# A change to a kernel

A Trainium2 kernel in raw Bass. Each change is traced through the code before it is run; then its result is given, and at the end why.

## The inputs

From the reference program:

~~~python
D_MODEL = 2048
BATCH = 1
SEQ = 256
DEPTH = 1
CHUNK = 64
N_BRANCH = 4
BRANCH_WIDTH = D_MODEL // 2
POOL_WIDTH = BRANCH_WIDTH
POOL_WINDOWS = (2, 4, 8, 16)
POOL_GROUP = POOL_WIDTH // len(POOL_WINDOWS)
SSD_INNER = BRANCH_WIDTH
SSD_HEADDIM = 64
SSD_HEADS = SSD_INNER // SSD_HEADDIM
SSD_STATE = 128
SSD_GROUPS = 4
SSD_HPG = SSD_HEADS // SSD_GROUPS
SSD_CONV = 4
SSD_CONV_DIM = SSD_INNER + 2 * SSD_GROUPS * SSD_STATE
SSD_NORM_GROUPS = SSD_GROUPS
HGRN_KDIM = 128
HGRN_HEADS = BRANCH_WIDTH // HGRN_KDIM
HGRN_VDIM = BRANCH_WIDTH // HGRN_HEADS
HGRN_KEY_WIDTH = HGRN_HEADS * HGRN_KDIM
HGRN_VAL_WIDTH = HGRN_HEADS * HGRN_VDIM
MEM_TOKENS = 256
MEM_HEADS = 4
MEM_WIDTH = BRANCH_WIDTH
MEM_HEAD_DIM = MEM_WIDTH // MEM_HEADS
IN_SPLITS = (POOL_WIDTH, SSD_INNER, SSD_CONV_DIM, SSD_HEADS,
             HGRN_KEY_WIDTH, HGRN_KEY_WIDTH, HGRN_VAL_WIDTH, HGRN_VAL_WIDTH,
             MEM_WIDTH, N_BRANCH * D_MODEL)
IN_COLS = sum(IN_SPLITS)
N_EXPERTS = 64
~~~

The reference program's inputs, by name, type and shape:

~~~text
x: float32 [1, 256, 2048]
mem: float32 [1, 256, 2048]
w_in: float32 [1, 2048, 17424]
conv_w: float32 [1, 4, 2048]
conv_b: float32 [1, 2048]
dt_bias: float32 [1, 16]
a_log: float32 [1, 16]
d_skip: float32 [1, 16]
ssd_norm: float32 [1, 1024]
pool_w: float32 [1, 4, 256, 256]
pool_scale: float32 [1, 1024]
hgrn_lb: float32 [1, 1024]
hgrn_norm: float32 [1, 128]
w_mem_kv: float32 [1, 2048, 2048]
w_branch: float32 [1, 4, 1024, 2048]
w_o: float32 [1, 2048, 2048]
ln1_g: float32 [1, 2048]
ln1_b: float32 [1, 2048]
w_router: float32 [1, 2048, 64]
router_bias: float32 [1, 64]
w_exp_gate: float32 [1, 64, 2048, 256]
w_exp_up: float32 [1, 64, 2048, 256]
w_exp_down: float32 [1, 64, 256, 2048]
w_sh_gate: float32 [1, 2048, 256]
w_sh_up: float32 [1, 2048, 256]
w_sh_down: float32 [1, 256, 2048]
ln2_g: float32 [1, 2048]
ln2_b: float32 [1, 2048]
~~~

## The kernel

This version passes the check below. Parts that the changes do not touch are left out, as marked.

~~~python
import concourse.bass as bass
from concourse import mybir
from concourse.alu_op_type import AluOpType as ALU
f32 = mybir.dt.float32
f32r = mybir.dt.float32r
i32 = mybir.dt.int32
u8 = mybir.dt.uint8
ACT = mybir.ActivationFunctionType
AX = mybir.AxisListType
P = 128
D = 2048
S = 256
TT = S // P
KT = D // P
PARTS = 4
UK, UC = 8, 256
# ... lines 17 to 19 left out
DBLK = D // UC
UM = 12
WC = 512
WK = 4
WBLK = D // WC
UW = 24
OUT_ORDER = ((0, 0), (0, 1), (0, 2), (1, 0), (1, 1), (1, 2), (0, 3), (1, 3),
             (2, 0), (2, 1), (2, 2), (2, 3), (3, 0), (3, 1), (3, 2), (3, 3))
N_X = 4
N_KV = 16
N_P0 = N_X + N_KV
N_M0 = N_P0 + PARTS * UP
N_O0 = N_M0 + DBLK * UM
# ... lines 33 to 38 stand in the diff
TOPK, GROUPS, TOPG = 8, 8, 4
PAIRS = E // 2
CAP = 64
ROUTED_SCALE = 2.5
MASK_SCORE = -1e4
FE = 256
# ... lines 45 to 50 left out
def build_trunk(nc, units, params, hnorm, wdt, dtb, alog, poolm, poolw, xtok, lnp, wrt, rbias, wgu, wd, out):
    base = 16512
    def at(name, kb, shape, dt=f32):
        return nc.alloc_sbuf_tensor_at(name, shape, dt, offset=base + int(kb * 1024))
    xhi = at("xhi", 0, [P, KT, S], f32r)
    xlo = at("xlo", 16, [P, KT, S], f32r)
    raw = [at(f"raw{s}", 32 + 8 * s, [P, UK * UC]) for s in range(RAW)]
    whi = [at(f"whi{s}", 56 + 8 * s, [P, UK * UC], f32r) for s in range(SPLIT)]
    wlo = [at(f"wlo{s}", 72 + 8 * s, [P, UK * UC], f32r) for s in range(SPLIT)]
    ident = at("ident", 88, [P, P])
    later = at("later", 88.5, [P, P])
    upto = at("upto", 89, [P, P])
    before = at("before", 89.5, [P, P])
    ones = at("ones", 90, [P, P])
# ... lines 65 to 104 left out
    up = tmp("up", [P, 4, 3 + S])
# ... lines 106 to 124 left out
    ghi = at("merged_hi", 112, [P, KT, S], f32r)
    glo = at("merged_lo", 128, [P, KT, S], f32r)
    sig = at("sig", 192, [P, 2, TT, WC])
    macc = at("macc", 200, [P, TT, WC])
    mtmp = at("mtmp", 204, [P, WC])
    htok = at("h", 144, [P, TT, D])
    lng = [at("ln1_gain", 96, [P, D]), at("ln2_gain", 0, [P, D])]
    lnb = [at("ln1_bias", 104, [P, D]), at("ln2_bias", 8, [P, D])]
    bns = at("bns", 204, [P, TT, 4, 6])
# ... lines 134 to 162 stand in the diff
    wgt = at("wgt", 206.25, [P, TT, EP])
    slots = at("slots", 94.75, [P, CAP])
# ... lines 165 to 171 stand in the diff
    pick = at("pick", 200, [P, TT, 4, CAP], f32r)
    pickw = at("pickw", 202, [P, TT, 2, CAP])
    pickT = at("pickT", 203, [P, TT, P], f32r)
    eth = at("eth", 90.5, [P, FE])
    eact = at("eact", 91.5, [P, FE])
    eactT = at("eactT", 92.5, [P, 2, P])
    pickwT = at("pickwT", 93.5, [P, TT * P])
    wslot = at("wslot", 207.5, [P, 1])
    bank = [nc.alloc_psum_tensor(f"bank{b}", [P, 512], f32) for b in range(8)]
    def sem(name):
        return nc.alloc_semaphore(name)
    raw_full = [sem(f"raw_full{s}") for s in range(RAW)]
    hi_done, lo_done, unit_used = sem("hi_done"), sem("lo_done"), sem("unit_used")
    par_in, const_ok, dt_in = sem("par_in"), sem("const_ok"), sem("dt_in")
    mem_read = sem("mem_read")
    lb_e, lb_x = sem("lb_ready"), sem("lb_exp")
# ... lines 188 to 193 left out
    def dense(pe, n, u, out_bank, act_hi, act_lo, kofs, first, last, tokens_stationary):
        hi, lo = whi[u % SPLIT], wlo[u % SPLIT]
        pe.wait_ge(lo_done, n + 1)
        m = None
        for t in range(2):
            for k in range(UK):
                wh, wl = (w[:, k * UC:(k + 1) * UC] for w in (hi, lo))
                xh, xl = act_hi[:, kofs + k, :], act_lo[:, kofs + k, :]
                for j, (w, x) in enumerate(((wh, xh), (wh, xl), (wl, xh))):
                    if tokens_stationary:
                        lhsT, rhs = x[:, t * P:(t + 1) * P], w
                    else:
                        lhsT, rhs = w[:, t * P:(t + 1) * P], x
                    m = nc.tensor.matmul(out_bank[:, t * UC:(t + 1) * UC], lhsT, rhs,
                                         start=first and t == 0 and k == 0 and j == 0,
                                         stop=last and k == UK - 1 and j == 2, skip_group_check=True)
        m.then_inc(unit_used, 1)
        return m
    def dense_wide(pe, n, u, banks, act_hi, act_lo, kofs, first, last):
        hi, lo = whi[u % SPLIT], wlo[u % SPLIT]
        pe.wait_ge(lo_done, n + 1)
        m = None
        for t in range(TT):
            for k in range(WK):
                wh, wl = (w[:, k * WC:(k + 1) * WC] for w in (hi, lo))
                xh, xl = (x[:, kofs + k, t * P:(t + 1) * P] for x in (act_hi, act_lo))
                for j, (x, w) in enumerate(((xh, wh), (xh, wl), (xl, wh))):
                    m = nc.tensor.matmul(banks[t][:, :], x, w, start=first and k == 0 and j == 0,
                                         stop=last and k == WK - 1 and j == 2)
        m.then_inc(unit_used, 1)
        return m
    names = ("u_ok pmix_in pw_in dp_ps dp_ok yp_ps yp_ok qm_ok vm_ok sc_ps nmx_ok p_ok pn_ok pt_ps pt_ok cx_ps cx_ok "
             "f_exp kk_ok qt_ok lev_ps lev_ok lev_k x_ps x_ok vh_ok gt_ok gs_ok o_ps osq_ok oss_ps ovar_ok osd_ok yh_ok "
             "up_ok cv_ok tc_ok xc_ok xtp_ps xt_ok cb_ps cb_ok ta_ok dec_ps dec_ok g_ok y_ps tz_ok y1_ok ysq_ok "
             "yss_ps yvar_ok ysd_ok ys_ok vch").split()
    s = {n: sem("part_" + n) for n in names}
    dt_ps, dt_e, dt_l, dt_a, dt_w = sem("dt_ps"), sem("dt_e"), sem("dt_l"), sem("dt_a"), sem("dt_w")
    upz = sem("up_zeroed")
# ... lines 232 to 239 stand in the diff
         "gu_free wslot_ok y_split pick_ok pickw_ok ga_ps xg_act xg_dve gu_ps th_ok a_ok ch at_ps at_ok pt_ps pt_ok y_ps y_ok "
         "sc_ps acc_ok zero round_end out_ok g2 d_free".split()}
    gu_full = [sem(f"expert_gu_full{c}") for c in range(4)]
    d_full = [sem(f"expert_d_full{c}") for c in range(2)]
    VC = 35
    def unit_wait(i, per, b, u):
        assert per % RAW == 0
        return (i * (per // RAW) + (b + u) // RAW + 1) * 16
# ... lines 248 to 250 left out
    def _(sp):
        for u in range(RAW):
            sp.dma_start(raw[u][:, :], units[u]).then_inc(raw_full[u], 16)
        sp.dma_start(wdt_raw[:, :], wdt).then_inc(dt_in, 16)
        sp.dma_start(par[:, :, :], params).then_inc(par_in, 16)
        sp.dma_start(hnw[:, 0:1], hnorm).then_inc(par_in, 16)
        sp.dma_start(dtbias[:, :], dtb).then_inc(par_in, 16)
        sp.dma_start(aneg[:, :], alog).then_inc(par_in, 16)
        with sp.Fori(1, N_UNITS // RAW) as r:
            for u in range(RAW):
                sp.wait_ge(hi_done, r * RAW + (u + 1 - RAW))
                sp.wait_ge(lo_done, r * RAW + (u + 1 - RAW))
                sp.dma_start(raw[u][:, :], units[r * RAW + u]).then_inc(raw_full[u], 16)
        def load_down(pair, it):
# ... lines 265 to 279 stand in the diff
        with sp.If(n_rounds > 1):
            with sp.Fori(1, n_rounds) as b:
                with sp.Fori(0, PAIRS) as pair:
                    load_pair(b * PAIRS + pair, pair)
        sp.wait_ge(ex["gu_free"], n_rounds * (4 * PAIRS) + START)
        sp.dma_start(lng[1][:, :], lnp[2].partition_broadcast(P)).then_inc(ex["g2"], 16)
        sp.dma_start(lnb[1][:, :], lnp[3].partition_broadcast(P)).then_inc(ex["g2"], 16)
        for t in range(TT):
            for c in range(2):
                sp.wait_ge(og["scaled_ok"], 4 * TT + t * 4 + c * 2 + 2)
                sl = slice(c * 1024, (c + 1) * 1024)
                sp.dma_start(out[t * P:(t + 1) * P, sl], acc[t][:, sl]).then_inc(ex["out_ok"], 16)
        sp.wait_ge(ex["out_ok"], 32 * TT)
# ... lines 293 to 297 left out
    def _(pool):
# ... lines 299 to 326 left out
        with pool.Fori(0, PARTS) as p:
            pool.wait_ge(s["cx_ps"], p + START)
            pool.wait_ge(mem_read, NH)
            pool.wait_ge(unit_used, 2 * NH)
            nc.gpsimd.tensor_copy(vm[:, :, :], vmem[:, :, bass.ts(p, UC)]).then_inc(s["vm_ok"], 1)
        for i, n in enumerate((0, 2, 3)):
# ... lines 333 to 343 left out
            nc.gpsimd.tensor_tensor(ylo[n][:, :, :], yT[:, n, :, :], yhi[n][:, :, :].bitcast(f32), ALU.subtract)\
                .then_inc(mg["y_lo"], 1)
        pool.dma_start(rbias_t[:, :], rbias.partition_broadcast(P)).then_inc(og["w_in"], 16)
        pool.wait_ge(unit_used, N_M0 + (WBLK - 1) * UW + 12 - N_X)
        for t in range(TT):
            pool.dma_start(htok[:, t, :], xtok[t * P:(t + 1) * P, :]).then_inc(og["x_in"], 16)
        pool.wait_ge(mg["block_ok"], 2 * WBLK + START)
        pool.wait_ge(unit_used, N_O0 - N_X)
# ... lines 352 to 362 stand in the diff
            pe.wait_ge(dt_w, 2)
            pe.wait_ge(lo_done, len(FIRST))
            for t in range(TT):
                for k in range(KT):
                    sl = slice(t * P, (t + 1) * P)
                    nc.tensor.matmul(bank[7][:, 32 * t:32 * t + 32], xhi[:, k, sl],
                                     wdt_st[:, k, :, :].rearrange("p a h -> p (a h)"), start=k == 0, stop=False,
                                     skip_group_check=True)
# ... lines 371 to 386 left out
        def part(p, last_part):
# ... lines 388 to 416 left out
            def level(l):
# ... lines 418 to 421 left out
                for h in range(2):
                    if l < LEVELS - 1:
                        for t in range(TT):
                            sl = slice(t * P, (t + 1) * P)
# ... lines 426 to 561 left out
        def merge_turn(b):
            pe.wait_ge(mg["sum_ok"], b + 1)
            for i in range(2):
# ... lines 565 to 568 left out
                m.then_inc(mg["tr_ps"], 1)
# ... lines 570 to 574 left out
        for u, (c, kc) in enumerate(OUT_ORDER):
            banks = (bank[0:2], bank[2:4], bank[4:6], bank[0:2])[c]
            if u == 0:
                pe.wait_ge(mg["gate_ok"], 8 * WBLK + START)
            if u == 3:
                merge_turn(WBLK - 1)
                pe.wait_ge(mg["mul_ok"], 8 * WBLK + START)
# ... lines 582 to 619 stand in the diff
                    b = bank[2 + i % 5]
                    if i >= 5:
                        pe.wait_ge(sh["acc_ok"], i - 4)
                    for f in range(2):
                        sl = slice(f * 1024 + c * 512, f * 1024 + (c + 1) * 512)
                        for jj, (a, w) in enumerate(((shi, whi), (slo, whi), (shi, wlo))):
# ... lines 626 to 638 stand in the diff
        pe.wait_ge(sh["acc_ok"], 8)
        n_rounds = pe.value_load(rounds[0:1, 0:1], min_val=1, max_val=4)
        with pe.Fori(0, n_rounds) as b:
            pe.wait_ge(tk["lo_ok"], TT)
            def gather_block(i, j, before):
                pe.wait_ge(ex[("xg_act", "xg_dve")[j % 2]], b * (2 * PAIRS + 4) + before + START)
                for k in range(2):
                    o = bank[j % 2][:, k * Q4:(k + 1) * Q4]
                    sl = slice((2 * i + k) * P, (2 * i + k + 1) * P)
                    for t in range(TT):
                        for x, h in enumerate((tok_hi, tok_lo)):
                            mi = nc.tensor.matmul(o, h[:, t, sl], pick[:, t, :, :].rearrange("p j s -> p (j s)"),
                                                  start=t == 0 and x == 0, stop=t == TT - 1 and x == 1)
                mi.then_inc(ex["ga_ps"], 1)
            def scatter(i, chunks):
                for j in chunks:
                    t, c = j // 4, j % 4
                    pe.wait_ge(ex["acc_ok"], b * (8 * PAIRS + 8) + i * 8 + max(0, j - 1) + START)
                    for x, y in enumerate((yehi, yelo)):
                        mi = nc.tensor.matmul(bank[6 + c % 2][:, :], pickT[:, t, :], y[:, c * 512:(c + 1) * 512],
                                              start=x == 0, stop=x == 1)
                    mi.then_inc(ex["sc_ps"], 1)
# ... lines 661 to 663 left out
            with pe.Fori(0, PAIRS // 4) as four:
                for u in range(4):
# ... lines 666 to 672 left out
                    for c in range(4):
                        pe.wait_ge(gu_full[c], it * 16 + 16)
                        for k in range(4):
                            for j in range(2):
                                mi = nc.tensor.matmul(bank[3][CAP * j:CAP * j + CAP, :],
# ... lines 678 to 689 left out
                    for f in range(2):
                        mi = nc.tensor.transpose(bank[2][:, f * P:(f + 1) * P], eact[:, f * P:(f + 1) * P], ident[:, :])
# ... lines 692 to 696 left out
                    for t in range(TT):
                        mi = nc.tensor.transpose(bank[2][:, S + t * P:S + (t + 1) * P],
# ... lines 699 to 719 left out
    def _(act):
        for n, what in enumerate(FIRST):
# ... lines 722 to 730 left out
        def hi(n, u, count):
            act.wait_ge(raw_full[u % RAW], count)
            act.wait_ge(unit_used, n - N_X - SPLIT + 1)
            nc.scalar.activation(whi[u % SPLIT][:, :], raw[u % RAW][:, :], ACT.Copy).then_inc(hi_done, 1)
# ... lines 735 to 850 left out
        nc.scalar.activation(yhi[1][:, :, :], yT[:, 1, :, :], ACT.Copy).then_inc(mg["y1_hi"], 1)
        with act.Fori(0, WBLK) as b:
            for u in range(4, UW + 5):
                if u > 4:
                    hi(b * UW + (N_M0 + u), N_M0 + u, unit_wait(b, UW, N_M0, u))
                if u in (5, 11, 17, 23):
                    n = u // 6
                    act.wait_ge(unit_used, b * UW + (N_M0 + 6 * n + 4 - N_X))
# ... lines 859 to 862 left out
                if u == UW + 4:
                    act.wait_ge(mg["y_lo"], 3)
                    act.wait_ge(mg["y1_lo"], 1)
                    for i in range(2):
                        act.wait_ge(mg["tr_ps"], b * 2 + (i + 1))
                        nc.scalar.activation(ghi[:, bass.ds(b * 4 + 2 * i, 2), :],
# ... lines 869 to 912 stand in the diff
            def gathered(buf, i, before):
                act.wait_ge(ex["ga_ps"], b * (4 * PAIRS + 8) + before + 1 + START)
                nc.scalar.activation(xg[buf][:, 2 * i:2 * i + 2, :], bank[0][:, :].rearrange("p (k s) -> p k s", k=2),
                                     ACT.Copy).then_inc(ex["xg_act"], 1)
            for j in range(0, 8, 2):
                gathered(0, j, j)
            with act.Fori(0, PAIRS // 4) as four:
                for u in range(4):
# ... lines 921 to 924 left out
                    nc.scalar.activation(eth[:, :], bank[3][:, 0:FE], ACT.Tanh, scale=0.5).then_inc(ex["th_ok"], 1)
# ... lines 926 to 937 left out
                    for c in range(4):
                        act.wait_ge(ex["y_ps"], it * 4 + (c + 1) + START)
                        nc.scalar.activation(yehi[:, c * 512:(c + 1) * 512], bank[(4, 5, 0, 1)[c]][:, :], ACT.Copy,
                                             scale=wslot[:, :]).then_inc(ex["y_ok"], 1)
        norm_part(1)
    @block.vector
    def _(dve):
        V = nc.vector
        def lo(u, n, dst=None, src_hi=None):
            dve.wait_ge(hi_done, n + 1)
            V.tensor_tensor(wlo[u % SPLIT][:, :], raw[u % RAW][:, :], whi[u % SPLIT][:, :].bitcast(f32),
                            ALU.subtract).then_inc(lo_done, 1)
        for n, what in enumerate(FIRST):
# ... lines 951 to 954 left out
            else:
                h, l, j = what
                sl = slice(UK * j, UK * j + UK)
# ... lines 958 to 1192 left out
        with dve.Fori(0, WBLK) as b:
            c = [0]
            def mstep(ins):
                c[0] += 1
                ins.then_inc(mg["ch"], 1)
                dve.wait_ge(mg["ch"], b * 5 + c[0])
            for u in range(4, UW + 5):
                if u > 4:
                    lo(N_M0 + u, b * UW + (N_M0 + u))
                if u in (7, 13, 19, 25):
                    n = u // 6 - 1
                    dve.wait_ge(unit_used, b * UW + (N_M0 + 6 * n + 6 - N_X))
                    for t in range(TT):
                        dve.wait_ge(mg["gate_ok"], b * 8 + (2 * n + t + 1) + START)
                        dst = macc[:, t, :] if n == 0 else mtmp[:, :]
# ... lines 1208 to 1210 left out
                        if n > 0:
                            ins = V.tensor_tensor(macc[:, t, :], macc[:, t, :], mtmp[:, :], ALU.add)
                            if n == 3 and t == TT - 1:
                                ins.then_inc(mg["sum_ok"], 1)
                                dve.wait_ge(mg["sum_ok"], b + 1)
                            else:
                                mstep(ins)
                if u == UW + 4:
                    for i in range(2):
                        dve.wait_ge(mg["hi_ok"], b * 2 + (i + 1))
                        ks = bass.ds(b * 4 + 2 * i, 2)
                        V.scalar_tensor_tensor(glo[:, ks, :], bank[6 + i][:, :].rearrange("p (k t) -> p k t", k=2), 0.5,
                                               ghi[:, ks, :].bitcast(f32), ALU.mult, ALU.subtract)\
                            .then_inc(mg["block_ok"], 1)
            assert c[0] == 5
        def residual(c, units):
            dve.wait_ge(unit_used, N_O0 + units - N_X)
            for t in range(TT):
# ... lines 1229 to 1240 stand in the diff
            ins.then_inc(rt["ch"], 1)
            dve.wait_ge(rt["ch"], lch[0])
        def chunk_stats(src, c):
            for t in range(TT):
                lstep(V.bn_stats(bns[:, t, c, :], src[t][:, c * 512:(c + 1) * 512]))
        def norm_stats(k):
            for t in range(TT):
                lstep(V.bn_aggr(bna[:, t, :], bns[:, t, :, :]))
            V.tensor_scalar(bnr[:, :, 0:1], bna[:, :, 1:2], EPS, None, ALU.add).then_inc(og["stats_ok"], 1)
            dve.wait_ge(og["sd_ok"], k + 1)
            lstep(V.reciprocal(bnr[:, :, 2:3], bnr[:, :, 1:2]))
        def norm_scale(k, t, sl):
# ... lines 1253 to 1304 stand in the diff
        lstep(V.tensor_tensor(gcmp[:, :, :, :], ga, gb, ALU.is_equal))
        lstep(V.tensor_tensor(gcmp[:, :, :, :], gcmp[:, :, :, :],
                              glt[:, :, :].unsqueeze(1).broadcast_to([P, TT, GROUPS, GROUPS]), ALU.mult))
        lstep(V.tensor_tensor(gcmp2[:, :, :, :], ga, gb, ALU.is_gt))
        lstep(V.tensor_tensor(gcmp[:, :, :, :], gcmp[:, :, :, :], gcmp2[:, :, :, :], ALU.add))
        lstep(V.tensor_reduce(gpen[:, :, :], gcmp[:, :, :, :], AX.X, ALU.add))
        lstep(V.tensor_scalar(gmask[:, :, :], gpen[:, :, :], float(TOPG), None, ALU.is_lt))
# ... lines 1312 to 1316 left out
        for t in range(TT):
            lstep(V.max(top8[:, t, :], masked[:, t, :]))
            lstep(V.match_replace(repl[:, t, :], top8[:, t, :], masked[:, t, :], -3e38))
        V.tensor_tensor(sel[:, :, :], masked[:, :, :], repl[:, :, :], ALU.not_equal).then_inc(rt["sel_ok"], 1)
        def acc_start(chunks):
            for i in chunks:
                j, t, cc = i // 4, i // 2 % 2, i % 2
                dve.wait_ge(sh["dps"], i + 1)
# ... lines 1325 to 1350 stand in the diff
        n_rounds = dve.value_load(rounds[0:1, 0:1], min_val=1, max_val=4)
        with dve.Fori(0, n_rounds) as b:
            def choose(g):
                r = rank[:, :, bass.ds(g * 4, 4)].unsqueeze(3).broadcast_to([P, TT, 4, CAP])
                sl = slots[:, :].unsqueeze(1).unsqueeze(1).broadcast_to([P, TT, 4, CAP])
                V.tensor_tensor(pick[:, :, :, :], sl, r, ALU.is_equal).then_inc(ex["pick_ok"], 1)
            def weigh(g):
                r = rank[:, :, bass.ds(g * 2, 2)].unsqueeze(3).broadcast_to([P, TT, 2, CAP])
                w = wgt[:, :, bass.ds(g * 2, 2)].unsqueeze(3).broadcast_to([P, TT, 2, CAP])
                sl = slots[:, :].unsqueeze(1).unsqueeze(1).broadcast_to([P, TT, 2, CAP])
                V.tensor_tensor(pickw[:, :, :, :], sl, r, ALU.is_equal).then_inc(ex["round_end"], 1)
                dve.wait_ge(ex["round_end"], b * (PAIRS + 2) + (g + 1))
                V.tensor_tensor(pickw[:, :, :, :], pickw[:, :, :, :], w, ALU.mult).then_inc(ex["pickw_ok"], 1)
            def gathered(buf, i, before):
                dve.wait_ge(ex["ga_ps"], b * (4 * PAIRS + 8) + before + 1 + START)
                V.tensor_copy(xg[buf][:, 2 * i:2 * i + 2, :], bank[1][:, :].rearrange("p (k s) -> p k s", k=2))\
                    .then_inc(ex["xg_dve"], 1)
            def add_out(i, chunks):
                for j in chunks:
                    t, c = j // 4, j % 4
                    dve.wait_ge(ex["sc_ps"], b * (8 * PAIRS + 8) + (i * 8 + j + 1))
                    a = acc[t][:, c * 512:(c + 1) * 512]
# ... lines 1373 to 1386 stand in the diff
                    it = b * PAIRS + pair
                    buf, half = 1 - u // 2, u % 2
                    dve.wait_ge(ex["th_ok"], it + 1)
                    dve.wait_ge(ex["at_ps"], it + START)
                    V.scalar_tensor_tensor(eact[:, :], eth[:, :], 1.0, bank[3][:, 0:FE], ALU.add, ALU.mult)\
                        .then_inc(ex["ch"], 1)
                    dve.wait_ge(ex["ch"], it + 1)
                    V.scalar_tensor_tensor(eact[:, :], eact[:, :], 0.5, bank[3][:, FE:2 * FE], ALU.mult, ALU.mult)\
                        .then_inc(ex["a_ok"], 1)
# ... lines 1396 to 1404 left out
                    for c in range(4):
                        dve.wait_ge(ex["y_ok"], it * 4 + (c + 1) + START)
                        sl = slice(c * 512, (c + 1) * 512)
                        V.scalar_tensor_tensor(yelo[:, sl], bank[(4, 5, 0, 1)[c]][:, :], wslot[:, :],
                                               yehi[:, sl].bitcast(f32), ALU.mult, ALU.subtract).then_inc(ex["y_split"], 1)
# ... lines 1410 to 1416 left out
            V.tensor_scalar(rank[:, :, :], rank[:, :, :], float(CAP), None, ALU.subtract).then_inc(ex["round_end"], 1)
# ... lines 1418 to 1429 left out
def _wide(w):
    return w.reshape(WK, P, WC).transpose(1, 0, 2).reshape(P, WK * WC)
def _wide_columns(w):
    return [_wide(w[k:k + WK * P]) for k in range(0, w.shape[0], WK * P)]
def _columns(w):
    return [_unit(w[k:k + UK * P]) for k in range(0, w.shape[0], UK * P)]
def kernel(**inputs):
# ... lines 1437 to 1440 left out
    w_in, w_branch = v["w_in"][0], v["w_branch"][0]
# ... lines 1442 to 1446 left out
    units = []
# ... lines 1448 to 1450 left out
    for p in range(PARTS):
        for o in (o_mem, o_pool, o_f, o_q, o_xbc):
            units += _columns(w_in[:, o + p * UC:o + (p + 1) * UC])
        o_b, o_c = o_xbc + W + p * P, o_xbc + W + W // 2 + p * P
        units += _columns(np.concatenate([w_in[:, o_b:o_b + P], w_in[:, o_c:o_c + P]], axis=1))
        for o in (o_g, o_i, o_z):
            units += _columns(w_in[:, o + p * UC:o + (p + 1) * UC])
    for b in range(WBLK):
        sl = slice(b * WC, (b + 1) * WC)
# ... lines 1460 to 1467 stand in the diff
    params = np.zeros((P, PARTS, NP), np.float32)
    for p in range(PARTS):
        for t, c in enumerate((p * UC, p * UC + P, W + p * P, W + W // 2 + p * P)):
            params[:, p, 4 * t:4 * t + 4] = v["conv_w"][0][:, c:c + P].T
            params[:, p, 16 + t] = v["conv_b"][0][c:c + P]
        for j in range(2):
            c = p * UC + j * P
# ... lines 1475 to 1510 left out
~~~

## The check

Each version is built for the chip and then run in the instruction-level simulator with its race detector on. The run must end, and the outputs must be finite and agree with the reference within bounds. A version can fail by a data race, a semaphore race, a deadlock, NaN or inf, wrong values, a read of memory that it has not written, or a refusal by the build. The simulator fills memory that was never written with NaN and refuses most reads of bytes that still belong to an earlier tile.

## Change 1, to the kernel above

~~~diff
--- before.py
+++ after.py
@@ -33,6 +33,9 @@
 N_S0 = N_O0 + 2 * DBLK
 N_D0 = N_S0 + 4
 N_UNITS = N_D0 + 2
+LAST = (("o", 0), ("o", 1), ("o", 2), ("o", 3), ("o", 4), ("o", 5), ("s", 0), ("o", 6), ("o", 7), ("s", 1), ("o", 8),
+        ("o", 9), ("s", 2), ("o", 10), ("o", 11), ("s", 3), ("o", 12), ("o", 13), ("o", 14), ("o", 15), ("d", 0), ("d", 1))
+AT = {w: N_O0 + i for i, w in enumerate(LAST)}
 START = 1
 RAW, SPLIT = 3, 2
 E = 64
@@ -134,29 +137,29 @@
     bna = at("bna", 204.25, [P, TT, 2])
     bnr = at("bnr", 204.5, [P, TT, 4])
     wrt_raw = at("wrt_raw", 192, [P, KT, E])
-    wrt_st = at("wrt_stacked", 196, [P, KT, 2 * E], f32r)
     hhi = at("hhi", 112, [P, KT, S], f32r)
     hlo = at("hlo", 128, [P, KT, S], f32r)
-    stack_id = at("stack_id", 95.5, [P, E])
-    rsum = at("rsum", 104.5, [P, S])
-    sth = at("sth", 96, [P, 2 * S])
-    sact = at("sact", 98, [P, 2 * S])
-    shi = at("shi", 100, [P, 2, S], f32r)
-    slo = at("slo", 102, [P, 2, S], f32r)
+    hT = at("hT", 128, [P, KT, S])
+    s_hi = [at(f"s_hi{j}", (0, 16, 160, 176)[j], [P, UK * UC], f32r) for j in range(4)]
+    s_lo = [at(f"s_lo{j}", (8, 24, 168, 184)[j], [P, UK * UC], f32r) for j in range(4)]
+    sth = at("sth", 112, [P, 2 * S])
+    sact = at("sact", 114, [P, 2 * S])
+    shi = at("shi", 116, [P, 2, S], f32r)
+    slo = at("slo", 118, [P, 2, S], f32r)
     EE = [P, TT, E]
-    score, choice, masked, repl, sel, wsel, rtmp = (at(f"router{j}", 105.5 + j * 0.5, EE) for j in range(7))
-    gmax = at("gmax", 109, [P, TT, GROUPS, 8])
-    gsum = at("gsum", 109.5, [P, TT, GROUPS])
-    gcmp = at("gcmp", 109.75, [P, TT, GROUPS, GROUPS])
-    gcmp2 = at("gcmp2", 110.25, [P, TT, GROUPS, GROUPS])
-    gmask = at("gmask", 110.75, [P, TT, GROUPS])
-    gpen = at("gpen", 111, [P, TT, GROUPS])
-    top8 = at("top8", 111.25, [P, TT, 8])
-    wsum = at("wsum", 111.5, [P, TT, 2])
+    score, choice, masked, repl, sel, wsel, rtmp = (at(f"router{j}", 90.5 + j * 0.5, EE) for j in range(7))
+    gmax = at("gmax", 94, [P, TT, GROUPS, 8])
+    gsum = at("gsum", 200, [P, TT, GROUPS])
+    gcmp = at("gcmp", 200.25, [P, TT, GROUPS, GROUPS])
+    gcmp2 = at("gcmp2", 200.75, [P, TT, GROUPS, GROUPS])
+    gmask = at("gmask", 201.25, [P, TT, GROUPS])
+    gpen = at("gpen", 201.5, [P, TT, GROUPS])
+    top8 = at("top8", 201.75, [P, TT, 8])
+    wsum = at("wsum", 202, [P, TT, 2])
     rbias_t = at("router_bias", 95.25, [P, E])
     glt = at("group_before", 95, [P, GROUPS, GROUPS])
     acc = [at("acc0", 32, [P, D]), at("acc1", 192, [P, D])]
-    tok_hi = at("h_tok_hi", 128, [P, TT, D], f32r)
+    tok_hi = at("h_tok_hi", 96, [P, TT, D], f32r)
     tok_lo = at("h_tok_lo", 144, [P, TT, D], f32r)
     EP = E + 8
     rank = at("rank", 205.5, [P, TT, EP])
@@ -165,7 +168,7 @@
     rounds = at("rounds", 207.25, [P, 1], i32)
     rcnt = at("rcnt", 207.3125, [P, 4])
     wgu_t = [at(f"wgu{c}", (0, 16, 160, 176)[c], [P, 2, 4, 2 * FE]) for c in range(4)]
-    wd_t = [at("wd0", 112, [P, 2, D]), at("wd1", 96, [P, 2, D])]
+    wd_t = [at("wd0", 128, [P, 2, D]), at("wd1", 112, [P, 2, D])]
     xg = [at(f"xg{j}", 40 + 16 * j, [P, KT, Q4]) for j in range(2)]
     yehi = at("ye_hi", 72, [P, D], f32r)
     yelo = at("ye_lo", 80, [P, D], f32r)
@@ -232,8 +235,8 @@
     dt_chain = sem("dt_chain")
     mg = {n: sem("merge_" + n) for n in "y1_hi y1_lo y_hi y_lo gate_ok mul_ok block_ok ch sum_ok tr_ps hi_ok".split()}
     og = {n: sem("out_" + n) for n in
-         "x_in res_ok ln_in stats_ok sd_ok nrm_ok scaled_ok tr_ps hi_ok lo_ok ln_ch w_in whi_ok wlo_ok".split()}
-    rt = {n: sem("router_" + n) for n in "ps sum_ok lg_ps exp_ok sel_ok rk_ps ch rounds_ok ready".split()}
+         "x_in res_ok ln_in stats_ok sd_ok nrm_ok scaled_ok tr_ps ht_ok hi_ok lo_ok ln_ch w_in".split()}
+    rt = {n: sem("router_" + n) for n in "ps exp_ok sel_ok rk_ps ch rounds_ok ready".split()}
     tk = {n: sem("tokens_" + n) for n in "alpha_ok hi_ok lo_ok".split()}
     sh = {n: sem("shared_" + n) for n in "th_ok a_ok hi_ok lo_ok acc_ok ch dps".split()}
     ex = {n: sem("expert_" + n) for n in
@@ -265,15 +268,19 @@
             for c in range(2):
                 if it is not None:
                     sp.wait_ge(ex["d_free"] if c == 0 else ex["y_ps"], (it if c == 0 else it * 4) + START)
+                elif c == 1:
+                    sp.wait_ge(sh["dps"], 8)
                 sp.dma_start(wd_t[c][:, :, :], wd[pair, c]).then_inc(d_full[c], 16)
         def load_pair(it, pair):
             for c in range(4):
                 sp.wait_ge(ex["gu_free"], it * 4 + (c - 3) + START)
                 sp.dma_start(wgu_t[c][:, :, :, :], wgu[pair, c]).then_inc(gu_full[c], 16)
             load_down(pair, it)
-        sp.wait_ge(sh["dps"], 8)
+        for c in range(4):
+            sp.wait_ge(unit_used, N_S0 + c + 1 - N_X)
+            sp.dma_start(wgu_t[c][:, :, :, :], wgu[0, c]).then_inc(gu_full[c], 16)
+        load_down(0, None)
         sp.wait_ge(rt["rounds_ok"], 1)
-        load_down(0, None)
         with sp.Fori(1, PAIRS) as pair:
             load_pair(pair, pair)
         n_rounds = sp.value_load(rounds[0:1, 0:1], min_val=1, max_val=4)
@@ -352,11 +359,6 @@
         pool.dma_start(wrt_raw[:, :, :], wrt).then_inc(og["w_in"], 16)
         pool.dma_start(lng[0][:, :], lnp[0].partition_broadcast(P)).then_inc(og["ln_in"], 16)
         pool.dma_start(lnb[0][:, :], lnp[1].partition_broadcast(P)).then_inc(og["ln_in"], 16)
-        for t in range(TT):
-            pool.wait_ge(tk["alpha_ok"], TT)
-            pool.wait_ge(tk["hi_ok"], t + 1)
-            nc.gpsimd.tensor_tensor(tok_lo[:, t, :], htok[:, t, :], tok_hi[:, t, :].bitcast(f32), ALU.subtract)\
-                .then_inc(tk["lo_ok"], 1)
     @block.tensor
     def _(pe):
         def dt_mm():
@@ -582,38 +584,67 @@
             if c == 3 and kc == 0:
                 pe.wait_ge(og["res_ok"], 2 + START)
             pe.wait_ge(mg["block_ok"], 2 * (kc + 1) + START)
-            dense_wide(pe, N_O0 + u, N_O0 + u, banks, ghi, glo, WK * kc, kc == 0, kc == 3)
-        for k2 in range(KT // 2):
+            dense_wide(pe, AT["o", u], N_O0 + u, banks, ghi, glo, WK * kc, kc == 0, kc == 3)
+        def turn(k2):
             b = bank[3 + k2 % 4]
             pe.wait_ge(og["scaled_ok"], (k2 // 2 + 1) * TT)
             if k2 >= 4:
-                pe.wait_ge(og["lo_ok"], k2 - 3)
+                pe.wait_ge(og["hi_ok"], k2 - 3)
             for j in range(2):
                 for t in range(TT):
                     k = 2 * k2 + j
                     mi = nc.tensor.transpose(b[:, j * S + t * P:j * S + (t + 1) * P], htok[:, t, k * P:(k + 1) * P], ident[:, :])
             mi.then_inc(og["tr_ps"], 1)
-        pe.wait_ge(og["lo_ok"], KT // 2)
-        pe.wait_ge(og["wlo_ok"], 1)
-        for k in range(KT):
-            for j, xx in enumerate((hhi, hlo)):
-                mi = nc.tensor.matmul(bank[7][:, 0:S], wrt_st[:, k, :], xx[:, k, :], start=k == 0 and j == 0,
-                                      stop=k == KT - 1 and j == 1)
-        mi.then_inc(rt["ps"], 1)
-        for c in range(2):
-            for j in range(2):
-                n = N_S0 + 2 * c + j
-                dense(pe, n, n, bank[c], hhi, hlo, UK * j, j == 0, j == 1, False)
-            if c == 0:
-                pe.wait_ge(rt["sum_ok"], 1)
+        def logits(c):
+            pe.wait_ge(og["w_in"], 32)
+            pe.wait_ge(og["ht_ok"], 2 * c + 2)
+            for k in range(4 * c, 4 * c + 4):
                 for t in range(TT):
-                    mi = nc.tensor.matmul(bank[7][:, S + t * E:S + (t + 1) * E], rsum[:, t * P:(t + 1) * P], stack_id[:, :],
-                                          start=True, stop=True)
-                mi.then_inc(rt["lg_ps"], 1)
+                    mi = nc.tensor.matmul(bank[(7, 2)[t]][:, 0:E], hT[:, k, t * P:(t + 1) * P], wrt_raw[:, k, :],
+                                          start=k == 0, stop=k == KT - 1)
+            mi.then_inc(rt["ps"], 1)
+        def shared(u, t, ks):
+            j, out_bank = u // 2, bank[u % 2]
+            pe.wait_ge(og["lo_ok"], 4 * j + 4)
+            pe.wait_ge(lo_done, AT["s", u] + 1)
+            for k in ks:
+                wh, wl = (w[:, k * UC + t * P:k * UC + (t + 1) * P] for w in (s_hi[u], s_lo[u]))
+                xh, xl = hhi[:, UK * j + k, :], hlo[:, UK * j + k, :]
+                for i, (w, x) in enumerate(((wh, xh), (wh, xl), (wl, xh))):
+                    mi = nc.tensor.matmul(out_bank[:, t * UC:(t + 1) * UC], w, x, start=j == 0 and t == 0 and k == 0 and i == 0,
+                                          stop=j == 1 and k == UK - 1 and i == 2, skip_group_check=True)
+            if t == TT - 1 and ks[-1] == UK - 1:
+                mi.then_inc(unit_used, 1)
+        every = range(UK)
+        for k2 in range(4):
+            turn(k2)
+        logits(0)
+        turn(4)
+        turn(5)
+        logits(1)
+        logits(2)
+        pe.wait_ge(og["res_ok"], 8 + START)
+        shared(0, 0, every)
+        turn(6)
+        turn(7)
+        shared(0, 1, every[:4])
+        logits(3)
+        shared(0, 1, every[4:])
+        for u in range(1, 3):
+            for t in range(TT):
+                shared(u, t, every)
+        shared(3, 0, every)
+        pe.wait_ge(rt["sel_ok"], 1)
+        nc.tensor.matmul(bank[7][:, 0:E], before[:, :], sel[:, 0, :], start=True, stop=True)
+        nc.tensor.matmul(bank[7][:, E:2 * E], before[:, :], sel[:, 1, :], start=True, stop=False)
+        nc.tensor.matmul(bank[7][:, E:2 * E], ones[:, :], sel[:, 0, :], start=False, stop=True)
+        nc.tensor.matmul(bank[7][:, 2 * E:3 * E], ones[:, :], sel[:, 0, :], start=True, stop=False)
+        nc.tensor.matmul(bank[7][:, 2 * E:3 * E], ones[:, :], sel[:, 1, :], start=False, stop=True).then_inc(rt["rk_ps"], 1)
+        shared(3, 1, every)
         pe.wait_ge(sh["lo_ok"], 1)
         for j in range(2):
             n = N_D0 + j
-            pe.wait_ge(lo_done, n + 1)
+            pe.wait_ge(lo_done, AT["d", j] + 1)
             for t in range(TT):
                 for c in range(2):
                     i = 4 * j + 2 * t + c
@@ -626,13 +657,6 @@
                             mi = nc.tensor.matmul(b[:, :], a[:, f, t * P:(t + 1) * P], w[n % SPLIT][:, sl],
                                                   start=f == 0 and jj == 0, stop=f == 1 and jj == 2)
                     mi.then_inc(sh["dps"], 1)
-                    if i == 5:
-                        pe.wait_ge(rt["sel_ok"], 1)
-                        nc.tensor.matmul(bank[7][:, 0:E], before[:, :], sel[:, 0, :], start=True, stop=True)
-                        nc.tensor.matmul(bank[7][:, E:2 * E], before[:, :], sel[:, 1, :], start=True, stop=False)
-                        nc.tensor.matmul(bank[7][:, E:2 * E], ones[:, :], sel[:, 0, :], start=False, stop=True)
-                        nc.tensor.matmul(bank[7][:, 2 * E:3 * E], ones[:, :], sel[:, 0, :], start=True, stop=False)
-                        nc.tensor.matmul(bank[7][:, 2 * E:3 * E], ones[:, :], sel[:, 1, :], start=False, stop=True).then_inc(rt["rk_ps"], 1)
         pe.wait_ge(sh["dps"], 8)
         pe.sem_inc(unit_used, 2)
         pe.wait_ge(rt["rounds_ok"], 1)
@@ -869,44 +893,46 @@
                                              bank[6 + i][:, :].rearrange("p (k t) -> p k t", k=2), ACT.Copy, scale=0.5)\
                             .then_inc(mg["hi_ok"], 1)
         act.wait_ge(unit_used, N_O0 - N_X)
-        for u in range(5, 16):
-            n = N_O0 + u
-            hi(n, n, (n // RAW + 1) * 16)
-            if u % 4 == 1:
-                act.dma_start(wgu_t[u // 4 - 1][:, :, :, :], wgu[0, u // 4 - 1]).then_inc(gu_full[u // 4 - 1], 16)
-        act.dma_start(wgu_t[3][:, :, :, :], wgu[0, 3]).then_inc(gu_full[3], 16)
+        def hi_last(what, j):
+            n = AT[what, j]
+            act.wait_ge(raw_full[n % RAW], (n // RAW + 1) * 16)
+            if what == "o":
+                act.wait_ge(unit_used, N_O0 + j - N_X - SPLIT + 1)
+                dst = whi[(N_O0 + j) % SPLIT]
+            elif what == "s":
+                dst = s_hi[j]
+            else:
+                act.wait_ge(unit_used, N_S0 - 1 + j - N_X)
+                dst = whi[(N_D0 + j) % SPLIT]
+            nc.scalar.activation(dst[:, :], raw[n % RAW][:, :], ACT.Copy).then_inc(hi_done, 1)
+        for what, j in LAST[5:-2]:
+            hi_last(what, j)
         def norm_part(k):
             act.wait_ge(og["stats_ok"], k + 1)
             nc.scalar.activation(bnr[:, :, 1:2], bnr[:, :, 0:1], ACT.Sqrt).then_inc(og["sd_ok"], 1)
-        act.wait_ge(og["w_in"], 32)
-        nc.scalar.activation(wrt_st[:, :, 0:E], wrt_raw[:, :, :], ACT.Copy).then_inc(og["whi_ok"], 1)
         norm_part(0)
+        nc.scalar.activation(bnr[:, :, 3], ones[:, 0:TT], ACT.Exp)
         for k2 in range(KT // 2):
             act.wait_ge(og["tr_ps"], k2 + 1)
-            nc.scalar.activation(hhi[:, 2 * k2:2 * k2 + 2, :], bank[3 + k2 % 4][:, :].rearrange("p (k t) -> p k t", k=2),
-                                 ACT.Copy).then_inc(og["hi_ok"], 1)
-        for n in (N_S0, N_S0 + 1):
-            hi(n, n, (n // RAW + 1) * 16)
-        act.wait_ge(rt["ps"], 1)
-        nc.scalar.activation(rsum[:, :], bank[7][:, 0:S], ACT.Copy).then_inc(rt["sum_ok"], 1)
+            b = bank[3 + k2 % 4][:, :].rearrange("p (k t) -> p k t", k=2)
+            nc.scalar.activation(hT[:, 2 * k2:2 * k2 + 2, :], b, ACT.Copy).then_inc(og["ht_ok"], 1)
+            nc.scalar.activation(hhi[:, 2 * k2:2 * k2 + 2, :], b, ACT.Copy).then_inc(og["hi_ok"], 1)
+            if k2 == 1:
+                hi_last("d", 0)
+        act.wait_ge(rt["ps"], 4)
+        for t in range(TT):
+            nc.scalar.activation(score[:, t, :], bank[(7, 2)[t]][:, 0:E], ACT.Exp, scale=-1.0).then_inc(rt["exp_ok"], 1)
+        hi_last("d", 1)
         act.wait_ge(og["scaled_ok"], 4 * TT)
+        for t in range(TT):
+            nc.scalar.activation(tok_hi[:, t, :], htok[:, t, :], ACT.Copy).then_inc(tk["hi_ok"], 1)
         nc.scalar.activation(acc[1][:, :], htok[:, 1, :], ACT.Copy, scale=ALPHA).then_inc(tk["alpha_ok"], 1)
-        for n in (N_S0 + 2, N_S0 + 3):
-            hi(n, n, (n // RAW + 1) * 16)
-        act.wait_ge(rt["lg_ps"], 1)
-        nc.scalar.activation(score[:, :, :], bank[7][:, S:S + TT * E].rearrange("p (t e) -> p t e", t=TT), ACT.Exp,
-                             scale=-1.0).then_inc(rt["exp_ok"], 1)
-        hi(N_D0, N_D0, (N_D0 // RAW + 1) * 16)
-        act.wait_ge(unit_used, N_D0 - 2 - N_X)
+        act.wait_ge(unit_used, N_S0 + 3 - N_X)
         nc.scalar.activation(sth[:, :], bank[0][:, :], ACT.Tanh, scale=0.5).then_inc(sh["th_ok"], 1)
-        act.wait_ge(lo_done, N_D0)
+        act.wait_ge(lo_done, AT["s", 3] + 1)
         nc.scalar.activation(acc[0][:, :], htok[:, 0, :], ACT.Copy, scale=ALPHA).then_inc(tk["alpha_ok"], 1)
-        hi(N_D0 + 1, N_D0 + 1, ((N_D0 + 1) // RAW + 1) * 16)
         act.wait_ge(sh["a_ok"], 1)
         nc.scalar.activation(shi[:, :, :], sact[:, :].rearrange("p (c t) -> p c t", c=2), ACT.Copy).then_inc(sh["hi_ok"], 1)
-        act.wait_ge(unit_used, N_D0 - N_X)
-        for t in range(TT):
-            nc.scalar.activation(tok_hi[:, t, :], htok[:, t, :], ACT.Copy).then_inc(tk["hi_ok"], 1)
         act.wait_ge(rt["rounds_ok"], 1)
         n_rounds = act.value_load(rounds[0:1, 0:1], min_val=1, max_val=4)
         with act.Fori(0, n_rounds) as b:
@@ -1229,12 +1255,12 @@
                 hs = htok[:, t, c * WC:(c + 1) * WC]
                 V.scalar_tensor_tensor(hs, hs, ALPHA, bank[(0, 2, 4, 0)[c] + t][:, :], ALU.mult, ALU.add)\
                     .then_inc(og["res_ok"], 1)
-        for u in range(5, 16):
-            lo(N_O0 + u, N_O0 + u)
-            if u == 8:
-                dve.wait_ge(og["x_in"], 16 * TT)
-            if u in (8, 9, 13):
-                residual(*{8: (0, 7), 9: (1, 8), 13: (2, 12)}[u])
+        def lo_last(what, j):
+            n = AT[what, j]
+            h, l = {"o": (whi[(N_O0 + j) % SPLIT], wlo[(N_O0 + j) % SPLIT]), "s": (s_hi[j % 4], s_lo[j % 4]),
+                    "d": (whi[(N_D0 + j) % SPLIT], wlo[(N_D0 + j) % SPLIT])}[what]
+            dve.wait_ge(hi_done, n + 1)
+            V.tensor_tensor(l[:, :], raw[n % RAW][:, :], h[:, :].bitcast(f32), ALU.subtract).then_inc(lo_done, 1)
         lch = [0]
         def lstep(ins):
             lch[0] += 1
@@ -1253,52 +1279,45 @@
             v = (htok[:, t, :], acc[t])[k][:, sl]
             lstep(V.scalar_tensor_tensor(v, v, bna[:, t, 0:1], lng[k][:, sl], ALU.subtract, ALU.mult))
             V.scalar_tensor_tensor(v, v, bnr[:, t, 2:3], lnb[k][:, sl], ALU.mult, ALU.add).then_inc(og["scaled_ok"], 1)
-        dve.wait_ge(og["res_ok"], 6 + START)
-        for c in range(3):
-            chunk_stats([htok[:, t, :] for t in range(TT)], c)
-        dve.wait_ge(og["whi_ok"], 1)
-        V.tensor_tensor(wrt_st[:, :, E:2 * E], wrt_raw[:, :, :], wrt_st[:, :, 0:E].bitcast(f32), ALU.subtract)\
-            .then_inc(og["wlo_ok"], 1)
-        lstep(V.tensor_tensor(stack_id[:, :], ident[:, 0:E], ident[:, E:2 * E], ALU.add))
+        for what, j in LAST[5:-2]:
+            lo_last(what, j)
+            if what == "o" and j == 8:
+                dve.wait_ge(og["x_in"], 16 * TT)
+            if what == "o" and j in (8, 9, 13):
+                c = (8, 9, 13).index(j)
+                residual(c, (7, 8, 12)[c])
+                dve.wait_ge(og["res_ok"], 2 * c + 2 + START)
+                chunk_stats([htok[:, t, :] for t in range(TT)], c)
         residual(3, 16)
         dve.wait_ge(og["res_ok"], DBLK + START)
         chunk_stats([htok[:, t, :] for t in range(TT)], 3)
         norm_stats(0)
         dve.wait_ge(og["ln_in"], 32)
-        def h_low(k2):
-            dve.wait_ge(og["hi_ok"], k2 + 1)
-            sl = slice(2 * k2, 2 * k2 + 2)
-            V.tensor_tensor(hlo[:, sl, :], bank[3 + k2 % 4][:, :].rearrange("p (k t) -> p k t", k=2),
-                            hhi[:, sl, :].bitcast(f32), ALU.subtract).then_inc(og["lo_ok"], 1)
+        def h_low(c):
+            dve.wait_ge(rt["ps"], c + 1)
+            for k2 in (2 * c, 2 * c + 1):
+                dve.wait_ge(og["hi_ok"], k2 + 1)
+                sl = slice(2 * k2, 2 * k2 + 2)
+                V.tensor_tensor(hlo[:, sl, :], hT[:, sl, :], hhi[:, sl, :].bitcast(f32), ALU.subtract).then_inc(og["lo_ok"], 1)
         for c in range(4):
             for t in range(TT):
                 norm_scale(0, t, slice(c * 512, (c + 1) * 512))
-            if c > 0:
-                h_low(2 * c - 2)
-                h_low(2 * c - 1)
-        h_low(6)
-        h_low(7)
-        for n in (N_S0, N_S0 + 1):
-            lo(n, n)
-        for n in (N_S0 + 2, N_S0 + 3):
-            lo(n, n)
+            if c == 2:
+                h_low(0)
+                h_low(1)
+        h_low(2)
+        lstep(V.memset(rank[:, :, :], -1000.0))
+        lstep(V.memset(wgt[:, :, :], 0.0))
+        lo_last("d", 0)
+        h_low(3)
         dve.wait_ge(og["w_in"], 32)
-        dve.wait_ge(rt["exp_ok"], 1)
+        dve.wait_ge(rt["exp_ok"], TT)
         lstep(V.tensor_scalar(score[:, :, :], score[:, :, :], 1.0, None, ALU.add))
         lstep(V.reciprocal(score[:, :, :], score[:, :, :]))
         lstep(V.tensor_tensor(choice[:, :, :], score[:, :, :], rbias_t[:, :].unsqueeze(1).broadcast_to(EE), ALU.add))
         for t in range(TT):
             for g in range(GROUPS):
                 lstep(V.max(gmax[:, t, g, :], choice[:, t, g * 8:(g + 1) * 8]))
-        lo(N_D0, N_D0)
-        dve.wait_ge(sh["th_ok"], 1)
-        lstep(V.scalar_tensor_tensor(sact[:, :], sth[:, :], 1.0, bank[0][:, :], ALU.add, ALU.mult))
-        dve.wait_ge(unit_used, N_D0 - N_X)
-        V.scalar_tensor_tensor(sact[:, :], sact[:, :], 0.5, bank[1][:, :], ALU.mult, ALU.mult).then_inc(sh["a_ok"], 1)
-        dve.wait_ge(sh["hi_ok"], 1)
-        V.tensor_tensor(slo[:, :, :], sact[:, :].rearrange("p (c t) -> p c t", c=2), shi[:, :, :].bitcast(f32),
-                        ALU.subtract).then_inc(sh["lo_ok"], 1)
-        lo(N_D0 + 1, N_D0 + 1)
         lstep(V.tensor_tensor(gsum[:, :, :], gmax[:, :, :, 0], gmax[:, :, :, 1], ALU.add))
         ga = gsum[:, :, :].unsqueeze(2).broadcast_to([P, TT, GROUPS, GROUPS])
         gb = gsum[:, :, :].unsqueeze(3).broadcast_to([P, TT, GROUPS, GROUPS])
@@ -1325,26 +1344,34 @@
                 sl = slice(j * 1024 + cc * 512, j * 1024 + (cc + 1) * 512)
                 dve.wait_ge(tk["alpha_ok"], TT)
                 V.tensor_tensor(acc[t][:, sl], acc[t][:, sl], bank[2 + i % 5][:, :], ALU.add).then_inc(sh["acc_ok"], 1)
-        dve.wait_ge(rt["ps"], 1)
-        acc_start(range(4))
         dve.wait_ge(rt["sel_ok"], 1)
         lstep(V.tensor_tensor(wsel[:, :, :], score[:, :, :], sel[:, :, :], ALU.mult))
         lstep(V.tensor_reduce(wsum[:, :, 0:1], wsel[:, :, :], AX.X, ALU.add))
         lstep(V.reciprocal(wsum[:, :, 1:2], wsum[:, :, 0:1]))
-        lstep(V.memset(rank[:, :, :], -1000.0))
-        lstep(V.memset(wgt[:, :, :], 0.0))
         for t in range(TT):
             lstep(V.tensor_scalar(wgt[:, t, 0:E], wsel[:, t, :], wsum[:, t, 1:2], ROUTED_SCALE, ALU.mult, ALU.mult))
+        lo_last("d", 1)
+        dve.wait_ge(sh["th_ok"], 1)
+        lstep(V.scalar_tensor_tensor(sact[:, :], sth[:, :], 1.0, bank[0][:, :], ALU.add, ALU.mult))
         dve.wait_ge(rt["rk_ps"], 1)
         lstep(V.tensor_scalar(rtmp[:, :, :], bank[7][:, 0:2 * E].rearrange("p (t e) -> p t e", t=TT), 1000.0, None, ALU.add))
         lstep(V.tensor_tensor(rtmp[:, :, :], rtmp[:, :, :], sel[:, :, :], ALU.mult))
         lstep(V.tensor_scalar(rank[:, :, 0:E], rtmp[:, :, :], 1000.0, None, ALU.subtract))
+        dve.wait_ge(unit_used, N_D0 - N_X)
+        V.scalar_tensor_tensor(sact[:, :], sact[:, :], 0.5, bank[1][:, :], ALU.mult, ALU.mult).then_inc(sh["a_ok"], 1)
         lstep(V.tensor_reduce(rcnt[:, 0:1], bank[7][:, 2 * E:3 * E], AX.X, ALU.max))
         lstep(V.tensor_scalar(rcnt[:, 1:2], rcnt[:, 0:1], float(CAP), None, ALU.is_gt))
         lstep(V.tensor_scalar(rcnt[:, 2:3], rcnt[:, 0:1], float(2 * CAP), rcnt[:, 1:2], ALU.is_gt, ALU.add))
         lstep(V.tensor_scalar(rcnt[:, 3:4], rcnt[:, 0:1], float(3 * CAP), rcnt[:, 2:3], ALU.is_gt, ALU.add))
         V.tensor_scalar(rounds[:, 0:1], rcnt[:, 3:4], 1.0, None, ALU.add).then_inc(rt["rounds_ok"], 1)
-        acc_start(range(4, 8))
+        dve.wait_ge(sh["hi_ok"], 1)
+        V.tensor_tensor(slo[:, :, :], sact[:, :].rearrange("p (c t) -> p c t", c=2), shi[:, :, :].bitcast(f32),
+                        ALU.subtract).then_inc(sh["lo_ok"], 1)
+        dve.wait_ge(tk["alpha_ok"], TT)
+        for t in range(TT):
+            dve.wait_ge(tk["hi_ok"], t + 1)
+            V.tensor_tensor(tok_lo[:, t, :], htok[:, t, :], tok_hi[:, t, :].bitcast(f32), ALU.subtract).then_inc(tk["lo_ok"], 1)
+            acc_start(range(3 * t, 3 + 5 * t))
         dve.wait_ge(sh["acc_ok"], 8)
         dve.wait_ge(rt["rounds_ok"], 1)
         dve.wait_ge(unit_used, N_UNITS - N_X)
@@ -1373,14 +1400,14 @@
                     V.tensor_tensor(a, a, bank[6 + c % 2][:, :], ALU.add).then_inc(ex["acc_ok"], 1)
             dve.wait_ge(ex["ga_ps"], b * (4 * PAIRS + 8) + START)
             choose(0)
+            for j in range(1, 8, 2):
+                gathered(0, j, j)
+            choose(1)
             dve.wait_ge(ex["pt_ps"], b * PAIRS + START)
             weigh(0)
             V.memset(yehi[:, :].bitcast(f32), 0.0).then_inc(ex["zero"], 1)
             V.memset(yelo[:, :].bitcast(f32), 0.0).then_inc(ex["zero"], 1)
             V.memset(pickT[:, :, :].bitcast(f32), 0.0).then_inc(ex["zero"], 1)
-            for j in range(1, 8, 2):
-                gathered(0, j, j)
-            choose(1)
             with dve.Fori(0, PAIRS // 4) as four:
                 for u in range(4):
                     pair = four * 4 + u
@@ -1460,8 +1487,13 @@
         for n in range(4):
             units += _wide_columns(w_in[:, o_gate + n * D:o_gate + (n + 1) * D][:, sl])
             units += _wide_columns(w_branch[n][:, sl])
-    units += [_wide(v["w_o"][0][kc * WK * P:(kc + 1) * WK * P, c * WC:(c + 1) * WC]) for c, kc in OUT_ORDER]
-    units += _columns(v["w_sh_gate"][0]) + _columns(v["w_sh_up"][0])
+    gate, up = _columns(v["w_sh_gate"][0]), _columns(v["w_sh_up"][0])
+    for what, j in LAST[:-2]:
+        if what == "o":
+            c, kc = OUT_ORDER[j]
+            units.append(_wide(v["w_o"][0][kc * WK * P:(kc + 1) * WK * P, c * WC:(c + 1) * WC]))
+        else:
+            units.append((gate, up)[j % 2][j // 2])
     for c in range(2):
         w = v["w_sh_down"][0][:, c * 1024:(c + 1) * 1024]
         units.append(w.reshape(2, P, 1024).transpose(1, 0, 2).reshape(P, UK * UC))
~~~

### Trace

**Step 1. The hunks in order.**
- `LAST`, `AT`: stream order of the final 22 weight units.
- Buffers: `hT` at 128 KB on top of `hlo`; `s_hi/s_lo` at 0-32 and 160-192; `sth..slo` 112-120; router tiles 90.5-94.5 and 200-202; `tok_hi` 96; `wd_t` 128 and 112.
- Semaphores: `ht_ok` added; `whi_ok`, `wlo_ok`, `sum_ok`, `lg_ps` dropped.
- SP: loads all first `wgu` chunks itself; `load_down(0, None)` precedes the `rounds_ok` wait.
- Pool: `tok_lo` leaves for Vector.
- PE: `turn`, `logits` (banks 7, 2), `shared` (banks 0, 1); rank matmuls sit before `shared(3, 1)`.
- Act: `hi_last`, a dummy Exp, two copies per turned bank, earlier `tok_hi`.
- Vector: `lo_last`, `h_low(c)`, reordered router, `tok_lo`, `acc_start` ranges, `choose(1)` before `weigh(0)`.
- Host: units follow `LAST`.

**Step 2. Unit numbering.** A part has nine column groups of two units, so UP = 18. That gives N_P0 = 20, N_M0 = 92, N_O0 = 188, N_S0 = 204, N_D0 = 208 and N_UNITS = 210. `LAST` holds 16 + 4 + 2 = 22 entries. Positions: s0 194, s1 197, s2 200, s3 203, o12 204, o15 207, d0 208, d1 209. The merge loop's `u` up to 28 converts 188-192 (o0-o4), and `LAST[5:-2]` starts at o5. The host appends in the same order, with `(gate, up)[j % 2][j // 2]`. PE's `u // 2` and `u % 2` agree with that.

**Step 3. Split slots.** Is a slot overwritten before use? For o_j the wait is `N_O0 + j - N_X - SPLIT + 1`, the count after o_(j-2). d0 uses parity 208 % 2 = 0, last held by o14 (202 % 2 = 0). Its wait `N_S0 - 1 - N_X` is the count after o14. d1 waits for o15. Shared units use private buffers. Each is safe.

**Step 4. Raw ring.** Loading 209 needs both done counts at 207, and 208 needs 206. Act and Vector both finish o15 before the norm, so SP never waits on d0 for d1. Act's `hi_last("d", 0)` at `k2 == 1` can be met.

**Step 5. `acc[0]` over raw0.** raw0 holds the n % 3 == 0 units; the last is 207 (o15). Act now waits only for `lo_done` 204. Does the copy hit raw0 early? Act has already waited `scaled_ok` 8. Those increments follow Vector's `residual(3, 16)`, which waits for PE to consume o15, and PE waited `lo_done` 208. The order is transitive through semaphores, so the weaker wait does no harm.

**Step 6. `s_hi/s_lo` placement.** 0-32 is `xhi/xlo`, read by gate units; Act waited `N_O0 - N_X`. By s2 Act has also waited past o7, so merge operands are consumed. The earlier owners of 160-192 are placed by left-out lines. SP refills chunk c after `N_S0 + c + 1 - N_X`, exactly when unit s_c is consumed, and the 16 KB chunks coincide with each hi/lo pair.

**Step 7. Final projection.** Chunk 0 uses indices 0, 1, 2, 6 (wait 7), chunk 1 ends at 7 (wait 8), chunk 2 at 11 (wait 12). `residual` is called with those. PE's o12 waits `res_ok` 2 + START, given by `residual(0)` after lo of o8. Vector does not need o12 to reach it. Each statistics read waits its own `res_ok`.

**Step 8. Turns and logits, by hand.** Turns 0-3 need `scaled_ok` 2, 2, 4, 4. `logits(0)` needs `ht_ok` 2. Turns 4, 5 need `scaled_ok` 6 and `hi_ok` 1, 2. Vector stops in `h_low(0)` after c == 2, having given 6; `ps` 1 comes from `logits(0)`, `ps` 2 from `logits(1)` with `ht_ok` 4. It then does c == 3. PE goes on to `logits(2)` (`ht_ok` 6), `shared(0, 0)` (`lo_ok` 4, given by two `h_low` calls), and turns 6, 7 (`scaled_ok` 8, `hi_ok` 3, 4). `logits(3)` needs `ht_ok` 8. No cycle.

**Step 9. `hT` and `hlo` share bytes.** `hlo[:, sl] = hT[:, sl] - hhi[:, sl]` is same-address elementwise. `rt["ps"] >= c + 1` says PE has read precisely k 4c..4c+3. Act writes only other slices by then, because `hi_ok` covers the ones used. Bank reuse is covered as well: Vector's `h_low` no longer reads banks 3-6, and before turns 4-7 PE has waited both `hi_ok` and sufficient `ht_ok`.

**Step 10. Logit operands.** lhsT is fp32 [128, 128], rhs fp32 [128, 64], giving tokens by experts. The two tokens tiles use separate banks, so each `start` at k == 0 clears only its own group. In `shared`, one start clears the bank's bits, and the t = 1 columns overwrite first; the PSUM page of the Trainium skill describes just that idiom for disjoint columns. No other start falls in bank 0 or 1 during it.

**Step 11. `sth..slo` inside `hhi`.** Act writes `sth` after s2, while s3 still runs. s3 has j = 1 and reads k 8-15, bytes 120-128. The four scratch tiles end at 120. k 0-7 were last read by s1, which PE completed earlier. Bank 0 is complete after s2 (gate, second half), and PE then writes banks 1 and 7 only. Vector reads bank 1 after `N_D0 - N_X`.

**Step 12. Rank wait.** PE waits `sel_ok` before `shared(3, 1)`. Vector reaches `sel` through `exp_ok` 2, which needs `ps` 4 only. `a_ok` comes later and needs s3, which needs `sel_ok`. Vector's `th_ok` wait is met since s2 precedes the `sel_ok` wait on PE. Closed.

**Step 13. Token copies.** `tok_hi` (96-112) covers `lng[0]` and `lnb[0]`; `scaled_ok` 8 ends their reads. `acc[1]` covers `wrt_raw`; Act waited `ps` 4. `tok_lo` rewrites `htok` after `alpha_ok` 2 and `hi_ok`, and the transposes ended before Act passed `tr_ps` 8. `range(0, 3)` then `range(3, 8)` covers all eight; PE's waits at i = 5, 6, 7 need 1, 2, 3.

**Step 14. `wd_t`.** Chunk 0 (128-144) loads after s3's count, ending `hlo` reads. Chunk 1 (112-128) waits `dps` 8, ending `shi/slo` reads.

**Step 15. Router tiles and dummy Exp.** Seven 512-byte tiles end at 94, `gmax` at 94.5, `slots` start 94.75. `eth` and its neighbours are written only after `rounds_ok`. `wsum` at 202 precedes `pickw` on Vector with waits. Exp writes `bnr[:, :, 3]`, never read elsewhere, disjoint bytes from column 2 that Vector uses concurrently. Input `ones` was written long before.

**Step 16. Expert prologue.** `choose(1)` waits through `gathered` for eight gathers of the old pick. The memsets still follow the `pt_ps` wait. Lines 661-663 on PE are left out; a wait there on `zero` before the gathers would deadlock, but nothing printed shows one.

**Step 17. Weighing.** No fault follows from printed lines. The riskiest access is `sth` written into `hhi` while s3 runs, closed by `act.wait_ge(unit_used, N_S0 + 3 - N_X)` and the 120 KB boundary. Next are the in-place `hlo`, closed by `rt["ps"]`, and the unseen PE prologue. The forecast is a pass.

Verdict before the run: it passes the check (chance of passing: 82 in 100).

### Result

The version passed the check. It also gave the right result on a Trainium2 chip.

## Why change 1 passed

A near version failed with a data race:

~~~text
RaceCondition: Single-core race (core 0)
READ(bnr_134) without proper synchronization with prior op WRITE(bnr_134) which is Activation instruction #367, but this READ is only synchronized with Activation instructions through #366.
Prior Instruction I-7124 : ACT Activation wait:S[out_stats_ok]>=1 out=[dt.float32@bnr_134_set+1:[[8, 128], [4, 2]]] in=[dt.float32@bnr_134_set:[[8, 128], [4, 2]], 0, 1, 0] func=ActivationFunctionType.Sqrt  update:S[out_sd_ok]++1
Current Instruction I-7125 : ACT Activation out=[dt.float32@bnr_134_set+3:[[8, 128], [4, 2]]] in=[dt.float32@bnr_134_set+1:[[8, 128], [4, 2]], 0, 1, 0] func=ActivationFunctionType.Exp 
~~~

From that version to this one:

~~~diff
--- before.py
+++ after.py
@@ -912,5 +912,5 @@
             nc.scalar.activation(bnr[:, :, 1:2], bnr[:, :, 0:1], ACT.Sqrt).then_inc(og["sd_ok"], 1)
         norm_part(0)
-        nc.scalar.activation(bnr[:, :, 3:4], bnr[:, :, 1:2], ACT.Exp)
+        nc.scalar.activation(bnr[:, :, 3], ones[:, 0:TT], ACT.Exp)
         for k2 in range(KT // 2):
             act.wait_ge(og["tr_ps"], k2 + 1)
~~~

It could most easily have broken at the unguarded instruction after `norm_part(0)`: `nc.scalar.activation(bnr[:, :, 3], ones[:, 0:TT], ACT.Exp)`. No wait stands between it and the Sqrt before it on the Scalar queue. It holds because its input is `ones` and its output is column 3, so it shares no bytes with the Sqrt, which reads column 0 and writes column 1. Printed Vector code uses columns 0, 1 and 2 only.

The near version read `bnr[:, :, 1:2]`. The message names the pair: I-7124 writes `bnr_134_set+1` and increments `out_sd_ok`; I-7125 reads `bnr_134_set+1` with no wait, synchronized only through #366 while the writer is #367. The one differing line removes that read.

The rule comes from the message: issue order on one engine does not order a read after a write. The VectorE page agrees, measuring stale reads on trn2 between consecutive DVE ops and for a ScalarE accumulator output used as the next op's `scale`. The near version on a chip: not run. Column 3 has no printed reader, so wrong output there is unlikely.

Elsewhere the reuse also has its guards: `act.wait_ge(unit_used, N_S0 + 3 - N_X)` (203) before `sth` overwrites `hhi`, and `dve.wait_ge(rt["ps"], c + 1)` before `hlo` overwrites `hT`.

The trace in hindsight. The forecast was right. Step 15 touches the deciding line, noting `ones` as input and column 3 as output, but never asks about the preceding Sqrt; step 17 ranks `sth` as riskiest.

Step 12 is false in "which needs ps 4 only": before the score Exp, Act also passes `tr_ps` 8 and, through `hi_last("d", 0)`, `unit_used` 199 and `raw_full` for unit 208. All can be met, so the conclusion stands.

Step 15's "written long before" for `ones` rests on left-out lines, as do step 6's owners of 160-192 and step 16's PE prologue. The pass settles these for the simulator's check; the separate chip run shows a right result.

To carry over. When a dummy or table-warming activation is added right after another Scalar instruction, check that it reads nothing its unwaited predecessor writes; sharing the queue does not order that read.
